# A change to a kernel

A Trainium2 kernel in raw Bass. Each change is traced through the code before it is run; then its result is given, and at the end why.

## The inputs

From the reference program:

~~~python
D_MODEL = 2048
BATCH = 1
SEQ = 256
DEPTH = 1
CHUNK = 64
D_MIX = D_MODEL
NORM_EPS = 1e-6
DSA_WIDTH = D_MIX // 2
DSA_HEAD_DIM = 128
DSA_HEADS = DSA_WIDTH // DSA_HEAD_DIM
IDX_HEADS = 16
IDX_DIM = 64
TOPK_MAX = 256
ROPE_THETA = 10000.0
RWKV_WIDTH = D_MIX - DSA_WIDTH
RWKV_HEAD_DIM = 64
RWKV_HEADS = RWKV_WIDTH // RWKV_HEAD_DIM
DECAY_LORA = 64
AICL_LORA = 64
GATE_LORA = 160
GN_EPS = 64e-5
N_GROUPS = 4
EXPERTS_PER_GROUP = 4
N_EXPERTS = N_GROUPS * EXPERTS_PER_GROUP
TOP_K_IN_GROUP = 2
D_EXPERT = 512
DSA_SPLITS = (DSA_WIDTH, DSA_WIDTH, DSA_WIDTH, IDX_HEADS * IDX_DIM, IDX_DIM, IDX_HEADS)
RWKV_SPLITS = (RWKV_WIDTH, DECAY_LORA, RWKV_WIDTH, RWKV_WIDTH, AICL_LORA, GATE_LORA)
DSA_COLS = sum(DSA_SPLITS)
RWKV_COLS = sum(RWKV_SPLITS)
IN_COLS = DSA_COLS + RWKV_COLS
A_HEADS = 8
A_EXPAND = 128
A_HEAD_V = 128
A_WIDTH = A_HEADS * A_EXPAND
A_CHUNK = 16
B_GROUPS = ((128, 1), (512, 4), (2048, 16))
B_HEADS_PER_GROUP = 4
B_HEAD_DIM = 64
C_WIDTH = 768
def setup_inputs(seed=0):
    out = dict(first_inputs(seed))
    for name, value in second_inputs(seed + 1).items():
        if name != "x":
            out[name + "_2"] = value
    return out
def setup_inputs(seed=0):
    import zlib
    import numpy as np
    out = dict(_drawn_inputs(seed))
    spreads = {}
    factors = {'q_gain': 7.277,
     'k_gain': 8.0,
     'k_k': 22.336,
     'k_a': 3.0,
     'ln_x_w': 6.824,
     'ln_x_b': 26.91,
     'b_route_group': 8.0,
     'b_route_expert': 29.315,
     'rel_bias_2': 49.662,
     'mix_norm_pre_2': 5.194,
     'mix_norm_post_2': 86.251,
     'b_gate_2': 37.926,
     'hgrn_norm_w_2': 53.989,
     'conv_b_2': 64.0,
     'conv_ln_g_2': 200.0,
     'conv_ln_b_2': 200.0,
     'mlp_norm_pre_2': 21.656,
     'mlp_norm_post_2': 88.651,
     'g_ffn': 4.797}
    for name, (base, spread) in spreads.items():
        noise = np.random.default_rng([zlib.crc32(name.encode()), seed]).standard_normal(out[name].shape)
        drawn = base * np.exp(spread * noise) if base else spread * noise
        out[name] = __import__('jax').numpy.asarray(drawn.astype(out[name].dtype))
    for name, factor in factors.items():
        out[name] = (out[name] * factor).astype(out[name].dtype)
    return out
~~~

## The kernel

This version passes the check below. Parts that the changes do not touch are left out, as marked.

~~~python
from contextlib import ExitStack
import numpy as np
import concourse.bass as bass
from concourse import mybir
F32 = mybir.dt.float32
F32R = mybir.dt.float32r
U32 = mybir.dt.uint32
ALU = mybir.AluOpType
ACT = mybir.ActivationFunctionType
AX = mybir.AxisListType
P = 128
D = 2048
S = 256
T = S // P
KT = D // P
RING = 8
FEW = 4
KC = 4
KT_HALF = KT // 2
NB = 512
# ... lines 21 to 29 left out
IN1 = DSA_COLS + RW_COLS
# ... lines 31 to 43 left out
W2 = IN2 // 16
# ... lines 45 to 66 left out
        block = u // (2 * h) == w // (2 * h)
# ... lines 68 to 77 left out
    half = width // 2
    inv = np.float32(10000.0) ** (-np.arange(half, dtype=np.float32) * np.float32(2.0 / width))
    ang = (np.arange(S, dtype=np.float32)[:, None] * inv[None, :]).astype(np.float32)
    both = np.stack([np.cos(ang.astype(np.float64)), np.sin(ang.astype(np.float64))])
# ... lines 82 to 110 left out
class Steps:
    def __init__(self, engine, sem):
        self.engine, self.sem, self.n = engine, sem, 0
    def __call__(self, ins):
        self.n += 1
        ins.then_inc(self.sem, 1)
        self.engine.wait_ge(self.sem, self.n)
        return ins
class Ring:
    def __init__(self, nc, sem, buf):
        self.buf = buf
        self.full = [sem(f"slot{i}_full") for i in range(RING)]
        self.free = [sem(f"slot{i}_free") for i in range(RING)]
        self.loads, self.uses = [0] * RING, [0] * RING
# ... lines 125 to 127 left out
    def load(self, sp, slot, src, k, cols=NB, view=None, split_out=None):
        if split_out is None:
            sp.wait_ge(self.free[slot], k)
        else:
            sp.wait_ge(*split_out)
        dst = (self.buf if view is None else view)[:, slot, :, 0:cols]
        sp.dma_start(dst, src).then_inc(self.full[slot], 16)
    def first(self, sp, src, slots=RING, begin=0, view=None, split_out=lambda j: None):
# ... lines 136 to 139 left out
    def rest(self, sp, src, iters, body, split, slots=RING, beside=lambda i, j: None, at_last=lambda: None):
# ... lines 141 to 153 left out
    def done(self, engine, j, i, body, slots=RING):
        engine.wait_ge(self.free[j % slots], i * (body // slots) + (self.uses[j % slots] + j // slots + 2))
    def used(self, iters, body, slots=RING):
# ... lines 157 to 160 left out
    def __init__(self, stage, ring, act, body, ready=None, slots=RING, width=NB, view=None, align=512):
        self.view = ring.buf if view is None else view
        self.ring, self.act, self.body, self.nc = ring, act, body, stage.chip.nc
        self.ready, self.slots = ready is not None, slots
        self.w = [stage.sb(f"w_{n}", [P, 4, self.HALF, width], F32R, align) for n in ("hi", "lo")]
        self.a = ready if self.ready else [stage.sb(f"a_{n}", [P, KT, S], F32R, align) for n in ("hi", "lo")]
        self.hi_done, self.lo_done, self.half_used, self.act_hi, self.act_lo = (
            stage.sem(n) for n in ("hi_done", "lo_done", "half_used", "act_hi", "act_lo"))
# ... lines 169 to 171 left out
    def begin_scalar(self, sc, cols=lambda j: NB):
# ... lines 173 to 177 left out
    def begin_vector(self, ve, cols=lambda j: NB):
# ... lines 179 to 195 left out
    def chunks(self, make, engine, i, first, last, cols=lambda j: NB):
# ... lines 197 to 202 left out
    def done(self, engine, j, i=0):
# ... lines 204 to 206 left out
    def last_in(self, slot, i=0):
        return self.out_of_ring(self.body - self.slots + slot, i)
    def half_done(self, engine, j):
        engine.wait_ge(self.half_used, j + 3)
    def hi_half(self, sc, j, half, i, cols=NB):
        ring, slot = self.ring, j % self.slots
# ... lines 213 to 220 left out
    def hi(self, sc, j, i, cols=NB):
        for half in range(2):
            self.hi_half(sc, j, half, i, cols)
    def lo_half(self, ve, j, half, i, cols=NB):
# ... lines 225 to 228 left out
    def lo(self, ve, j, i, cols=NB):
        for half in range(2):
            self.lo_half(ve, j, half, i, cols)
    def use_half(self, pe, j, half, out, parts, k0, first, last, cols=NB, tiles=T, i=0):
# ... lines 233 to 243 left out
    def use(self, pe, j, i, out, parts, k0, first, last, cols=NB, tiles=T):
        if not self.ready:
            pe.wait_ge(self.act_lo, k0 // KC + 1)
        for half in range(2):
            self.use_half(pe, j, half, out, parts, k0, first and half == 0, last and half == 1, cols, tiles, i)
# ... lines 249 to 265 left out
class Chip:
    def __init__(self, nc, ctx, dram):
        self.nc, self.dram = nc, dram
        self.psum = ctx.enter_context(nc.psum_tensor("psum", [P, 8, 512], F32))
        self.const = ctx.enter_context(nc.sbuf_tensor("const", [P, MAIN], F32))
        self.ring = Ring(nc, lambda n: ctx.enter_context(nc.semaphore(n)),
                         ctx.enter_context(nc.sbuf_tensor("ring", [P, RING, KC, NB], F32)))
        self.cols = ctx.enter_context(nc.sbuf_tensor("cols", [P, P], F32))
        self.warm = ctx.enter_context(nc.sbuf_tensor("warm", [P, 1], F32))
    def c(self, name):
        at, n = COL[name]
        return self.const[:, at:at + n]
    def warm_root(self):
        self.nc.scalar.activation(self.warm[:], self.c("ones")[:, 0:1], ACT.Sqrt)
class Stage:
    def __init__(self, chip, name):
        self.chip, self.name, self.ctx, self.sems = chip, name, ExitStack(), []
# ... lines 283 to 290 left out
    def sb(self, name, shape, dt=F32, align=32):
        return self.ctx.enter_context(self.chip.nc.sbuf_tensor(f"{self.name}_{name}", shape, dt, align_bytes=align))
    def sem(self, name):
        self.sems.append(self.chip.nc.alloc_semaphore(f"{self.name}_{name}"))
        return self.sems[-1]
# ... lines 296 to 300 left out
        self.chip, self.x, self.squares, self.sums, self.zero, self.split, self.gain = chip, x, squares, sums, zero, split, gain
# ... lines 302 to 312 left out
    def sync(self, sp):
        src = self.chip.dram["x"][0].rearrange("(t p) n -> t p n", p=P)
        for t in range(T):
            sp.dma_start(self.x[:, t], src[t]).then_inc(self.x_in[t], 16)
    def pool(self, po):
        self.chip.nc.gpsimd.memset(self.zero, 0.0).then_inc(self.cleared, 1)
# ... lines 319 to 321 left out
        for name, (at, n) in CC.items():
# ... lines 323 to 378 left out
        nc, step = self.chip.nc, Steps(ve, self.dve)
# ... lines 380 to 384 left out
CC = {}
# ... lines 386 to 388 left out
    CC[_k] = (_n, _r)
# ... lines 390 to 392 left out
    def __init__(self, chip, st, x, y, sums, out, gain, shift=None):
        self.chip, self.x, self.y, self.sums, self.out, self.gain, self.shift = chip, x, y, sums, out, gain, shift
        self.mean, self.rs, self.tmp = (st.sb(f"n_{n}", [P, T]) for n in ("mean", "rs", "tmp"))
        self.dve, self.asked, self.rooted, self.scaled, self.turned, self.left, self.left2 = (
            st.sem(f"n_{n}") for n in ("dve", "asked", "rooted", "scaled", "turned", "left", "left2"))
        self.groups = KT // 2
# ... lines 399 to 403 left out
        nc, step = self.chip.nc, Steps(ve, self.dve)
# ... lines 405 to 408 left out
        at = slice(q * NB, (q + 1) * NB)
# ... lines 410 to 412 left out
    def tensor(self, pe):
        nc = self.chip.nc
        for g in range(self.groups):
            pe.wait_ge(self.scaled, T * (g // 2 + 1))
            if g >= 6:
                pe.wait_ge((self.left, self.left2)[g % 2], (g - 6) // 2 + 1)
            turn(nc, pe, self.bank(g), self.chip.c("ident"),
                 [self.y[:, t, k * P:(k + 1) * P] for k in (2 * g, 2 * g + 1) for t in range(T)], self.turned)
# ... lines 421 to 453 left out
class Modulation:
    def __init__(self, chip, ctx):
        nc = chip.nc
        self.chip, self.used, self.loaded, self.left, self.start = chip, 0, 0, 0, 0
        self.row = ctx.enter_context(nc.sbuf_tensor("ada_row", [P, NB], F32))
        self.copied, self.stored = (ctx.enter_context(nc.semaphore(f"ada_{n}")) for n in ("copied", "stored"))
        at = CC["c_2"][0]
        self.c = lambda k: chip.cols[:, at + k:at + k + 1].broadcast_to([P, 32])
        self.bank = lambda part: chip.psum[:, 7]
    def source(self, i, j):
# ... lines 464 to 470 stand in the diff
        self.spent, self.summed = st.sem("spent"), st.sem("summed")
        self.units = 2 * self.SPARE
    def unit(self, u):
        group, k = divmod(u, KT)
# ... lines 475 to 481 stand in the diff
            group, part, half, k = self.unit(u)
            yield max(0, self.spare_tick(u - 3) + 1)
            if u >= 3:
                sp.wait_ge(self.spent, u - 2)
            at = part * D + half * (D // 2)
            sp.dma_start(self.tiles[u % 3], w[k * P:(k + 1) * P, at:at + D // 2]).then_inc(self.filled[u % 3], 16)
    def spare_vector(self, ve):
        nc, at = self.chip.nc, CC["c_2"][0]
        for u in range(self.units):
            group, part, half, k = self.unit(u)
            yield self.spare_tick(u)
            total, c = self.totals[group % 2], self.chip.cols[:, at + k:at + k + 1]
# ... lines 494 to 504 left out
    def spare_tensor(self, pe):
# ... lines 506 to 514 left out
                mm = nc.tensor.matmul(self.bank(part)[32 * b:32 * b + 32], self.chip.c("ones")[:, 0:32],
                                      self.totals[group % 2][:, n * NB:(n + 1) * NB], start=True, stop=True)
            mm.then_inc(self.summed, 1)
    def spare_scalar(self, sc):
        for part in range(self.SPARE // KT):
# ... lines 520 to 523 left out
        self.used = self.loaded = self.SPARE
    def begin(self):
        ring = self.chip.ring
        self.loads, self.uses, self.start = list(ring.loads), list(ring.uses), self.loaded
        self.loaded += RING
    def end(self, upto):
        ring, n = self.chip.ring, (upto - self.start) // RING
        ring.loads, ring.uses = [x + n - 1 for x in self.loads], [x + n for x in self.uses]
    def load(self, sp, upto):
        for j in range(self.loaded, upto):
            self.chip.ring.load(sp, j % RING, self.source(0, 0), self.loads[j % RING] + (j - self.start) // RING)
            self.loaded += 1
    def use(self, pe, n):
        ring, nc = self.chip.ring, self.chip.nc
# ... lines 538 to 544 left out
    def product(self, pe, j, tile):
        part, k = divmod(j, KT)
        for b in range(4):
            mm = self.chip.nc.tensor.matmul(self.bank(part)[32 * b:32 * b + 32], self.c(k), tile[:, b],
                                            start=(k == 0), stop=(k == KT - 1))
        return mm
# ... lines 551 to 555 left out
        part, nc = self.left, self.chip.nc
# ... lines 557 to 570 left out
        self.chip, self.k, self.kk = chip, kt, x1[:, 1].rearrange("p (t n) -> p t n", t=T)
# ... lines 572 to 578 left out
        self.stored = [st.sem(f"stored{n}") for n in range(2)]
# ... lines 580 to 583 left out
        at = DSA_COLS + a
# ... lines 585 to 588 left out
        at = 2 * T * AW
# ... lines 590 to 593 left out
    def pool(self, po):
        self.chip.nc.gpsimd.memset(self.ups[LW:P], 0.0).then_inc(self.padded, 1)
# ... lines 596 to 618 left out
        nc, step = self.chip.nc, Steps(ve, self.dve)
# ... lines 620 to 650 left out
def rwkv(chip, mixT, x1, vt, kt, bonus, ada, ahead):
    nc, d, bank = chip.nc, chip.dram, chip.psum
# ... lines 653 to 656 left out
    half = lambda i: slice(H * i, H * i + H)
    heads = lambda a: a.rearrange("p t (h c) -> p t h c", h=RH)
    with Stage(chip, "rw") as st:
# ... lines 660 to 665 left out
        norm, newton = (st.sb(n, [P, T, RH]) for n in ("norm", "newton"))
# ... lines 667 to 669 left out
        part = lambda i, n=1: vt[:] if i == 2 else pool_[:, 2048 * place[i]:2048 * (place[i] + n)]
# ... lines 671 to 703 left out
        at, mu_of = ahead.before, ahead.mu
        with nc.Block() as block:
            @block.sync
            def _(sp):
# ... lines 708 to 711 left out
                sp.dma_start(rate_row, row(d["k_a"])).then_inc(rate_in, 16)
# ... lines 713 to 716 left out
                chip.ring.first(sp, ada.source, 4)
# ... lines 718 to 724 stand in the diff
                sp.wait_ge(bonus_made, 2)
                sp.dma_start(mu_v, mu_of(2 * AW + LW, AW)).then_inc(v_in, 16)
            @block.gpsimd
            def _(po):
                step = Steps(po, pool_dve)
                po.wait_ge(masks_in, 16)
                eye = over(mask("rw_ident"), 1, SLOT)
                po.wait_ge(ready, 3)
                nc.gpsimd.tensor_copy(NT.rearrange("p (m n) -> p m n", n=H), eye).then_inc(nt_set, 1)
                po.wait_ge(v_in, 48)
# ... lines 735 to 887 left out
            def _(pe):
# ... lines 889 to 1002 left out
                for i in range(FILLS):
                    if i + 1 < FILLS:
                        make_x(i + 1)
# ... lines 1006 to 1012 stand in the diff
                    t, hp = divmod(g, 2)
# ... lines 1014 to 1088 left out
                    mm.then_inc(yo, 1)
# ... lines 1090 to 1104 stand in the diff
        norm, stat, newton = (st.sb(n, [P, T, RH]) for n in ("norm", "stat", "newton"))
# ... lines 1106 to 1108 left out
        with nc.Block() as block:
            @block.sync
            def _(sp):
                sp.dma_start(lnr[:, 0], row(d["ln_x_w"])).then_inc(rows_in, 16)
# ... lines 1113 to 1132 stand in the diff
                def turn_rows():
# ... lines 1134 to 1144 left out
                for j in range(body):
                    b, c = ORDER_OUT[j]
                    if j == turns_at:
                        turn_rows()
                    if c == 0 and b >= 2:
# ... lines 1150 to 1159 stand in the diff
                for q in range(2):
# ... lines 1161 to 1169 left out
                                   bank[:, 4 + g % 3].rearrange("p (k s) -> p k s", k=2)).then_inc(moved, 1)
# ... lines 1171 to 1181 stand in the diff
                lo = lambda first, end: split.chunks(split.lo, ve, 0, first, end)
                def leave(b):
                    split.done(ve, last(b))
                    n = slice(b * NB, (b + 1) * NB)
                    nc.vector.tensor_tensor(x1[:, :, n], x1[:, :, n], bank[:, pair(b)], ALU.add).then_inc(left, 1)
# ... lines 1187 to 1214 left out
                for j in range(5, body + 2):
                    if j < body:
                        lo(j, j + 1)
                    if j - 2 in [last(b) for b in range(D // NB)]:
                        if j - 2 == last(0):
# ... lines 1220 to 1228 stand in the diff
BOTH = 3
LOW = (0, SLOTS + CAP[3], SLOTS + CAP[3] + P, SLOTS)
class RouteInputs:
    def __init__(self, chip, st):
        self.d = chip.dram
        self.w, self.b = st.sb("w", [P, KT, NG + NE]), st.sb("b", [P, NG + NE])
        self.masks = st.sb("masks", [P, NCONST - RT0])
        self.w_in, self.b_in, self.masks_in = (st.sem(n) for n in ("w_in", "b_in", "masks_in"))
    def load(self, sp):
        w, b, d = self.w, self.b, self.d
        sp.dma_start(w[:, :, 0:NG], d["w_route_group"][0].rearrange("(k p) n -> p k n", p=P)).then_inc(self.w_in, 16)
        sp.dma_start(w[:, :, NG:], d["w_route_expert"][0].rearrange("(k p) n -> p k n", p=P)).then_inc(self.w_in, 16)
        sp.dma_start(b[:, 0:NG], row(d["b_route_group"])).then_inc(self.b_in, 16)
        sp.dma_start(b[:, NG:], row(d["b_route_expert"])).then_inc(self.b_in, 16)
        sp.dma_start(self.masks[:], d["consts"][:, RT0:NCONST]).then_inc(self.masks_in, 16)
def normed_parts(chip, name, x, y, parts, gain, ada, inputs):
    nc, bank = chip.nc, chip.psum
    with Stage(chip, name) as st:
        mean, scale, tmp = st.sb("mean", [P, T]), st.sb("scale", [P, T]), st.sb("tmp", [P, T])
        summed, dve, asked, rooted, scaled, turned, hi_made, lo_made = (
            st.sem(n) for n in ("summed", "dve", "asked", "rooted", "scaled", "turned", "hi_made", "lo_made"))
        groups = KT // 2
        src = lambda k: bank[:, k // 2 % 4, k % 2 * S:(k % 2 + 1) * S]
        with nc.Block() as block:
# ... lines 1253 to 1259 stand in the diff
                    nc.scalar.activation(y[:, t], x[:, t], ACT.Square, accum_out=mean[:, t:t + 1]).then_inc(summed, 1)
# ... lines 1261 to 1292 left out
class Routing:
    def __init__(self, ctx, nc):
        sb = lambda n, s, dt=F32, align=32: ctx.enter_context(nc.sbuf_tensor(f"rt_{n}", s, dt, align_bytes=align))
        self.order = sb("order", [P, NG], mybir.dt.int32)
        self.share, self.slot_share = sb("share", [P, T, EPG]), sb("slot_share", [P, NG, EPG])
        self.parts = [sb(f"a_{n}", [P, KT, S], F32R, ALIGN) for n in ("hi", "lo")]
        self.slot_parts = sb("s", [P, KT, T * PITCH], F32R)
# ... lines 1300 to 1303 left out
        at = group[ROUNDS[s][0]] * EPG + ROUNDS[s][1]
        return source(q // KC, at, q % KC) if is_up else source(2, at, q)
    return chunk
def route(chip, y, rt, back, gain, ada, inputs, source):
    nc, d, bank = chip.nc, chip.dram, chip.psum
    N = NG + NE
    with Stage(chip, "route") as st:
        w, b, masks, w_in, b_in, masks_in = inputs.w, inputs.b, inputs.masks, inputs.w_in, inputs.b_in, inputs.masks_in
        w_parts = [st.sb(f"w_{n}", [P, KT, N], F32R) for n in ("hi", "lo")]
# ... lines 1313 to 1317 left out
        big, kept, share = st.sb("big", [P, T, 8]), st.sb("kept", [P, T, 8]), st.sb("share", [P, T])
# ... lines 1319 to 1321 left out
        ahead, orders = st.sb("ahead", [P, T, NG]), st.sb("orders", [P, NG])
        slots = st.sb("slots", [P, T, SLOTS], F32R)
        exact = slots[:].bitcast(F32)
        y_hi, y_lo = (st.sb(f"y_{n}", [P, T, D], F32R) for n in ("hi", "lo"))
# ... lines 1326 to 1334 left out
        spare = (5, 6, 7, 0)
        gather = lambda k: bank[:, spare[k % 4], 0:SLOTS]
        with nc.Block() as block:
            @block.sync
            def _(sp):
                sp.wait_ge(ordered, 1)
                chip.ring.first(sp, expert_chunk(sp, rt, source))
            @block.tensor
            def _(pe):
# ... lines 1344 to 1349 left out
                pe.wait_ge(copied, 1)
                for t in range(T):
# ... lines 1352 to 1358 stand in the diff
                    nc.tensor.matmul(bank[:, 2, 0:NG], chip.c("ones"), pick[:, t], start=(t == 0), stop=(t == T - 1))
                nc.tensor.matmul(bank[:, 2, NG:2 * NG], mask("rt_ahead"), pick[:, 0], start=True, stop=True)
# ... lines 1361 to 1369 stand in the diff
                        pe.wait_ge(lo_made, k - 3)
                    for t in range(T):
                        for n, part in enumerate((y_hi, y_lo)):
# ... lines 1373 to 1501 left out
ROUNDS = ((1, 0), (1, 1), (1, 2), (1, 3), (2, 0), (2, 1), (2, 2), (2, 3),
          (3, 0), (0, 0), (3, 1), (0, 1), (3, 2), (0, 2), (3, 3), (0, 3))
N_UP, PAIRED, LAST = 8, 8, len(ROUNDS) - 1
# ... lines 1505 to 1511 left out
    both = "U0 t U1 d0 U2 d1 U3 d2 d3 U4 u0 U5 u1 U6 u2 U7 u3 u4 T u5 D0 u6 D1 u7 D2 D3"
# ... lines 1513 to 1521 left out
def experts(chip, x1, rt, back, he, sums, ada, mod, modc, squares, source, next_weights):
    nc, ring, bank, d = chip.nc, chip.ring, chip.psum, chip.dram
# ... lines 1524 to 1526 left out
    tiles = lambda s: T if rank(s) == 0 else 1
# ... lines 1528 to 1535 left out
        return 4 + (b % 2 if both(s) else b)
    ends = lambda s: rank(s) > 0 and ROUNDS[s][1] == EPG - 1
# ... lines 1538 to 1545 stand in the diff
            st.sem(n) for n in ("act_done", "he_done", "turned", "heT_hi", "heT_lo", "added", "placed", "returned"))
        below, gated, upped = (st.sem(n) for n in ("below", "gated", "upped"))
# ... lines 1548 to 1561 left out
        with nc.Block() as block:
# ... lines 1563 to 1571 stand in the diff
            def _(pe):
# ... lines 1573 to 1580 left out
                def down(s, b, j):
# ... lines 1582 to 1593 left out
                    split.use(pe, j, 0, lambda t: bank[0:wide(s), low(s, b) + t], he_parts(s), 0, True, True,
                              tiles=tiles(s))
# ... lines 1596 to 1682 left out
            def _(ve):
# ... lines 1684 to 1730 left out
                def give_back(s, b, low_bank):
# ... lines 1732 to 1734 left out
                        ve.wait_ge(added, 4 * last + b + 1)
# ... lines 1736 to 1750 stand in the diff
                        lo(0, j + 2, j + 3)
# ... lines 1752 to 1852 left out
                def step(i, e):
                    up(i, e, base(e), 0, n_up // 2)
                    pe.wait_ge(added, at(i, e, 4, 1))
                    turn_he(i, e - 1)
                    up(i, e, base(e), n_up // 2, n_up)
                    down(i, e, base(e) + n_up)
# ... lines 1859 to 1896 left out
                def step(i, e):
                    hi(i, base(e), 2, 4)
                    turned_hi(i, e)
                    hi(i, base(e), 4, 6)
                    f(i, e, base(e) + 3)
                    hi(i, base(e), 6, one + 2)
# ... lines 1903 to 2012 left out
    def __init__(self, *parts):
        self.now, self.parts = 0, [[part, next(part)] for part in parts]
# ... lines 2015 to 2023 left out
    def __init__(self, chip, st):
        self.slots = chip.ring.buf[:, FEW:].rearrange("p s k n -> p (s k n)")
        self.work = None
        self.tab, self.most, self.total = st.sb("tab", [BUCKETS + 1, BH]), st.sb("most", [P, 2, 1]), st.sb("total", [P, 2, 1])
# ... lines 2028 to 2034 left out
    def __init__(self, chip, st, rooms):
        self.chip = chip
        self.vec = tiled(rooms.flat(0, BH * BVEC), BVEC)
        self.tabw = tiled(rooms.flat(BH * BVEC, BH * P), P)[0:BUCKETS + 1]
        self.hot = tiled(rooms.flat(BH * BVEC + BH * P, len(GROUPS) * BVEC), BVEC)[0:BUCKETS + 1]
        self.tab = rooms.tab
        self.tab_in, self.dve, self.wide, self.made, self.vecs, self.stored = (
            st.sem(n) for n in ("tab_in", "tab_dve", "wide", "bias_made", "vecs", "rows_out"))
# ... lines 2043 to 2092 left out
    def sync(self, sp):
        d = self.chip.dram
        yield 0
        sp.dma_start(self.taps, d["conv_w_2"][0]).then_inc(self.taps_in, 16)
        yield self.start
        self.stored(sp, 4)
        for x, at in ((self.a, self.C0), (self.g, self.C0 + CW)):
            sp.dma_start(x, d["proj2"][:, at:at + CW].rearrange("(t p) n -> p t n", p=P)).then_inc(self.ag_in, 16)
# ... lines 2101 to 2419 left out
class DilatedAttention:
# ... lines 2421 to 2530 left out
    def vector(self, ve):
        nc, bank, n3, step = self.chip.nc, self.chip.psum, len(GROUPS), Steps(ve, self.dve)
        for m, (t, s) in enumerate(self.items):
# ... lines 2534 to 2547 left out
            step(nc.vector.reciprocal(self.total[:, m % 2], self.total[:, m % 2]))
            p = self.prob[:, m % 2, :, 0:keys]
            nc.vector.tensor_scalar(p, p, self.total[:, m % 2], None, ALU.mult).then_inc(self.normd, 1)
ROUNDS2 = D // NB
# ... lines 2552 to 2557 stand in the diff
    def __init__(self, chip, st, rooms, yT, part, post):
        self.chip, self.yT, self.post = chip, yT, post
        self.at = slice(part * D, (part + 1) * D)
        self.merged = yT[:].rearrange("p (t k) s -> p t (k s)", t=T)
# ... lines 2562 to 2567 left out
        (self.used, self.taken, self.dve, self.turned, self.m_hi, self.m_lo, self.row_in, self.rows_in, self.row_made,
         self.squared, self.left) = (
            st.sem(f"mg_{n}") for n in ("used", "taken", "dve", "turned", "m_hi", "m_lo", "row_in", "rows_in", "row_made",
                                        "squared", "left"))
    def wide(self, bank):
        return tiled(bank, S)
# ... lines 2574 to 2580 stand in the diff
    cols = lambda j: W2 if j < n_in * KC else NB
    rows = d["proj2"].rearrange("(t p) (b n) -> b p t n", p=P, n=W2)
    pair = lambda n: slice(n % 2 * T, n % 2 * T + T)
    of_span = lambda b: slice(2 * b, 2 * b + T)
    with Stage(chip, "mx") as st:
        split = Split(st, ring, yT, body, slots=FEW)
        norm = Normed(chip, st, x1, chip.ring.buf[:, FEW:FEW + T].rearrange("p t k n -> p t (k n)"), sums[:], yT, gain, shift)
# ... lines 2588 to 2591 left out
        rooms.work = early.enter_context(nc.sbuf_tensor("mx_work", [P, n_work], F32))
        evicted, b_in, b_hi, b_lo, b_used = (st.sem(n) for n in ("evicted", "b_in", "b_hi", "b_lo", "b_used"))
        stored = [st.sem(f"stored{n}") for n in range(2)]
        def in_dram(engine, n):
            for q in range(2):
                engine.wait_ge(stored[q], 16 * ((n + 1 - q) // 2))
        rows_ = BiasRows(chip, st, rooms)
        conv = Convolution(chip, st, rooms, yT, 34, in_dram)
        hg = Recurrence(chip, st, rooms, yT, conv.end, in_dram)
# ... lines 2601 to 2611 stand in the diff
                    if c == 0 and 0 <= g < GATES:
# ... lines 2613 to 2616 left out
                    if c == 0 and i == 0:
                        sp.wait_ge(da.ov_left, items)
                        in_dram(sp, n_in + 9)
                        mg.gates(sp, 0)
                        sp.dma_start(mg.row, row(d["mod"][0:1, mg.at])).then_inc(mg.row_in, 16)
# ... lines 2622 to 2627 left out
                    if c == 1 and i == 3:
                        sp.wait_ge(mg.taken, 3)
                        sp.dma_start(mg.bias, row(d["b_ada_2"][:, mg.at])).then_inc(mg.rows_in, 16)
                    if c == 1 and i == 4:
                        sp.wait_ge(mg.taken, 4)
                        sp.dma_start(mg.weight, row(d[mg.post])).then_inc(mg.rows_in, 16)
                    m = j + FEW
                    if m < body:
                        ap = weights(0, m)
                        ring.load(sp, m % FEW, ap, None, ap.shape[-1], split_out=split.out_of_ring(j))
                    tick()
                tick.rest()
# ... lines 2640 to 2648 stand in the diff
                    if c == half == 0 and n >= 2:
                        pe.wait_ge(evicted, n - 1)
                    if n == 0 and half == 0:
                        pe.wait_ge(split.act_lo, c + 1)
                    if c == half == 0 and gate:
                        pe.wait_ge(b_lo, n - n_in + 2)
# ... lines 2655 to 2659 left out
                def product(j, i, q, half):
# ... lines 2661 to 2673 left out
                def last_product(j, b, c, half):
                    if b == half == 0:
                        pe.wait_ge(mg.m_lo, c + 1)
                    if c == half == 0:
                        pe.wait_ge(mg.used, 3 * ROUNDS2 - 2 + min(b, 2))
# ... lines 2679 to 2684 left out
                def turn_merged(i):
# ... lines 2686 to 2691 stand in the diff
                              for k in range(2) for t in range(T)], mg.turned)
                split.begin_tensor(pe)
                norm.tensor(pe)
# ... lines 2695 to 2708 left out
            def _(sc):
                tick = Ticks(conv.scalar(sc), hg.scalar(sc), da.scalar(sc))
# ... lines 2711 to 2736 left out
                for j in range(body):
                    n, c = divmod(j, KC)
                    g = n - n_in + 1
                    for half in range(2):
# ... lines 2741 to 2769 left out
                        tick()
                tick.rest()
                chip.warm_root()
# ... lines 2773 to 2779 stand in the diff
                    nc.vector.tensor_tensor(x, x, bank[:, of_span(b)], ALU.mult).then_inc(mg.used, 1)
# ... lines 2781 to 2840 left out
class SparseAttention:
    A, B, C, E = 46, 68, 104, 156
# ... lines 2843 to 3207 left out
            def _(po):
                raw.pool(po)
                ahead.pool(po)
# ... lines 3211 to 3330 left out
def program(nc, d):
    src = load_order(d)
    with ExitStack() as ctx:
        chip = Chip(nc, ctx, d)
        gain = lambda n: chip.cols[:, CC[n][0]:CC[n][0] + KT]
        actT = ctx.enter_context(nc.sbuf_tensor("actT", [P, KT, S], F32))
        ada = Modulation(chip, ctx)
        x1 = ctx.enter_context(nc.sbuf_tensor("x1", [P, T, D], F32))
# ... lines 3339 to 3348 left out
        modc = ctx.enter_context(nc.sbuf_tensor("modc", [P, 6 * KT], F32))
        squares = ctx.enter_context(nc.sbuf_tensor("squares", [P, T, D // NB], F32))
        with ExitStack() as moe:
            rt = Routing(moe, nc)
            y = actT[:].rearrange("p (t k) s -> p t (k s)", t=T)
            with Stage(chip, "rin") as rin:
                inputs = RouteInputs(chip, rin)
# ... lines 3356 to 3368 stand in the diff
_INS = ["x", "g_mix", "w_in", "rwkv_shift_mix", "q_gain", "k_gain", "w0", "w_decay_up", "a0", "w_aicl_up",
        "w_gate_lora_up", "k_k", "k_a", "r_k", "ln_x_w", "ln_x_b", "w_out", "g_ffn", "w_route_group",
        "b_route_group", "w_route_expert", "b_route_expert", "w_e_gate", "w_e_up", "w_e_down", "c_2",
# ... lines 3372 to 3375 left out
def declare(nc, arrays):
    d = {n: nc.dram_tensor(f"in_{n}", a.shape, F32, kind="ExternalInput").ap() for n, a in arrays.items()}
    d["out"] = nc.dram_tensor("out_x", (1, S, D), F32, kind="ExternalOutput").ap()
    d["mod"] = nc.dram_tensor("mod", (2, 6 * D), F32, kind="Internal").ap()
    d["proj1"] = nc.dram_tensor("proj1", (S + 1, IN1), F32, kind="Internal").ap()
# ... lines 3381 to 3400 left out
~~~

## The check

Each version is built for the chip and then run in the instruction-level simulator with its race detector on. The run must end, and the outputs must be finite and agree with the reference within bounds. A version can fail by a data race, a semaphore race, a deadlock, NaN or inf, wrong values, a read of memory that it has not written, or a refusal by the build. The simulator fills memory that was never written with NaN and refuses most reads of bytes that still belong to an earlier tile.

## Change 1, to the kernel above

~~~diff
--- before.py
+++ after.py
@@ -464,7 +464,7 @@
         part, k = divmod(self.loaded + j, KT)
         w = self.chip.dram["w_ada_2"][0]
         return w[k * P:(k + 1) * P, part * D:(part + 1) * D].rearrange("p (b n) -> p b n", n=NB)
-    SPARE = 32
+    SPARE = 16
     def spares(self, st, tiles, totals, conditioned):
         self.tiles, self.totals, self.conditioned = tiles, totals, conditioned
         self.filled = [st.sem(f"filled{n}") for n in range(3)]
@@ -475,7 +475,7 @@
         part, half = divmod(group, 2)
         return group, part, half, k
     def spare_tick(self, u):
-        return 9 + 11 * u // 5 if u < 43 else 131 + 2 * (u - 43)
+        return 9 + 3 * u
     def spare_sync(self, sp):
         w = self.chip.dram["w_ada_2"][0]
         for u in range(self.units):
@@ -718,7 +718,7 @@
                 sp.dma_start(bonus_row, row(d["r_k"].rearrange("a h c -> a (h c)"))).then_inc(rk_in, 16)
                 chip.ring.first(sp, ada.source, RING, 4)
                 ada.begin()
-                ada.load(sp, 56)
+                ada.load(sp, 40)
                 sp.wait_ge(prod, 10)
                 sp.dma_start(tall(v), at(1, 2 * AW + LW, AW)).then_inc(v_in, 16)
                 sp.dma_start(tall(v_prev), at(0, 2 * AW + LW, AW)).then_inc(v_in, 16)
@@ -1006,7 +1006,7 @@
                     make_y(i)
                     if i in (0, 1, 2, 3):
                         ada.use(pe, 1)
-                pe.wait_ge(ada.copied, 3)
+                pe.wait_ge(ada.copied, 2)
                 pe.wait_ge(v_ready, 1)
                 pe.wait_ge(xs_left, FILLS)
                 for g in range(QUARTERS):
@@ -1090,15 +1090,14 @@
 ORDER_OUT = [(0, 0), (0, 1), (1, 0), (1, 1), (0, 2), (0, 3), (1, 2), (1, 3)] + [(b, c) for b in (2, 3) for c in range(KC)]
 def mix_output(chip, mixT, x1, vt, bonus, ada, weights, next_weights):
     nc, d, ring, bank = chip.nc, chip.dram, chip.ring, chip.psum
-    body, turns_at, spare = len(ORDER_OUT), 3, 8
+    body, turns_at, x_at = len(ORDER_OUT), 3, 8
     heads = lambda a: a.rearrange("p t (h c) -> p t h c", h=RH)
     tall = lambda a: a.rearrange("p (t n) -> p t n", t=T)
     y = tall(mixT[:, NH:].rearrange("p k s -> p (k s)"))
     gate, sq, v = tall(x1[:, 0]), tall(x1[:, 1]), tall(vt[:])
     pair = lambda b: slice((b % 2) * T, (b % 2) * T + T)
     last = lambda b: max(j for j, at in enumerate(ORDER_OUT) if at[0] == b)
-    spare_slot = lambda n: FEW + n % FEW
-    ada.end(56)
+    ada.end(40)
     with Stage(chip, "wout") as st:
         split = Split(st, ring, mixT, body, slots=FEW)
         lnr = st.sb("lnr", [P, 2, AW])
@@ -1113,20 +1112,17 @@
                 sp.dma_start(lnr[:, 1], row(d["ln_x_b"])).then_inc(rows_in, 16)
                 for j in range(body):
                     b, c = ORDER_OUT[j]
-                    if j == spare:
+                    if j == x_at:
                         sp.wait_ge(turned, 4)
                         sp.dma_start(x1[:], d["x"][0].rearrange("(t p) n -> p t n", p=P)).then_inc(x_in, 16)
+                        for s in range(FEW, RING):
+                            ring.load(sp, s, next_weights(0, s - FEW), ring.loads[s] + 1)
                     ring.load(sp, j % FEW, weights(0, b * KC + c), ring.loads[j % FEW] + 1,
                               split_out=split.out_of_ring(j - FEW) if j >= FEW else None)
-                    if j < spare:
-                        s = spare_slot(j)
-                        ring.load(sp, s, ada.source(0, j), ring.loads[s] + j // FEW + 1)
+                for s in range(FEW):
+                    ring.loads[s] += body // FEW
+                    ring.load(sp, s, next_weights(0, s + FEW), ring.loads[s] + 1, split_out=split.last_in(s))
                 for s in range(RING):
-                    ring.loads[s] += (body if s < FEW else spare) // FEW
-                ada.loaded += spare
-                for s in (4, 5, 6, 7, 0, 1, 2, 3):
-                    ring.load(sp, s, next_weights(0, s), ring.loads[s] + 1,
-                              split_out=split.last_in(s) if s < FEW else None)
                     ring.loads[s] += 1
             @block.tensor
             def _(pe):
@@ -1150,10 +1146,6 @@
                         pe.wait_ge(left, b - 1)
                     split.use(pe, j, 0, lambda t, b=b: bank[:, pair(b).start + t], split.parts,
                               c * KC, c == 0, c == KC - 1)
-                    if j < spare:
-                        s = spare_slot(j)
-                        pe.wait_ge(ring.full[s], 16 * (ring.uses[s] + j // FEW + 1))
-                        ada.product(pe, ada.used + j, ring.buf[:, s]).then_inc(ring.free[s], 1)
             @block.scalar
             def _(sc):
                 hi = lambda first, end: split.chunks(split.hi, sc, 0, first, end)
@@ -1171,11 +1163,7 @@
                 for q in range(2, KC):
                     sc.wait_ge(moved, 2 * (q - 1))
                     split.part_hi(q)
-                hi(5, spare + 3)
-                s = spare_slot(spare - 1)
-                sc.wait_ge(ring.free[s], ring.uses[s] + spare // FEW + 1)
-                ada.row_out(sc)
-                hi(spare + 3, body)
+                hi(5, body)
             @block.vector
             def _(ve):
                 step = Steps(ve, dve)
@@ -1220,9 +1208,6 @@
                             ve.wait_ge(x_in, 16)
                         leave(ORDER_OUT[j - 2][0])
         ring.used(1, body, FEW)
-        for s in range(FEW, RING):
-            ring.uses[s] += spare // FEW
-        ada.used += spare
 CAP, AT = (0, P, 86, 64), (0, 0, P, P + 86)
 SLOTS = AT[3] + CAP[3]
 PITCH, ALIGN = 280, 64
@@ -1253,7 +1238,6 @@
             @block.sync
             def _(sp):
                 inputs.load(sp)
-                ada.load(sp, 80)
             @block.scalar
             def _(sc):
                 for t in range(T):
@@ -1352,7 +1336,6 @@
                     mm = nc.tensor.transpose(bank[:, 1, t * N:(t + 1) * N], lgT[:, t * P:(t + 1) * P],
                                              chip.c("ident")[0:N, 0:N])
                 mm.then_inc(turned, 1)
-                ada.use(pe, 3)
                 pe.wait_ge(masks_in, 16)
                 pe.wait_ge(picked, 1)
                 for t in range(T):
@@ -1361,9 +1344,8 @@
                 nc.tensor.matmul(bank[:, 2, 2 * NG:3 * NG], chip.c("ones"), pick[:, 0], start=True, stop=False)
                 nc.tensor.matmul(bank[:, 2, 2 * NG:3 * NG], mask("rt_ahead"), pick[:, 1], start=False,
                                  stop=True).then_inc(counted, 1)
-                ada.use(pe, 5)
                 pe.wait_ge(slotted, 1)
-                pe.wait_ge(ada.copied, 5)
+                pe.wait_ge(ada.copied, 3)
                 pe.wait_ge(y_left, T)
                 def gather_in(k):
                     if k >= 4:
@@ -1538,8 +1520,8 @@
     with Stage(chip, "moe") as st:
         split = Split(st, ring, None, body, ready=rt.parts, align=ALIGN)
         heT = [st.sb(f"heT_{n}", [P, KC, S], F32R, ALIGN) for n in ("hi", "lo")]
-        n_mod = 5 * KT
-        mod_rows, mod_bias = (mod[0:n_mod, n * P:(n + 1) * P] for n in range(2))
+        n_sum, n_mod = 3 * KT, 5 * KT
+        mod_rows, mod_bias = (mod[0:r, n * P:(n + 1) * P] for n, r in enumerate((n_mod, n_sum)))
         mod_in, mod_dve, mod_turned, mod_made, squared = (
             st.sem(n) for n in ("mod_in", "mod_dve", "mod_turned", "mod_made", "squared"))
         act_done, he_done, turned, heT_hi, heT_lo, added, placed, returned = (
@@ -1563,9 +1545,11 @@
             @block.sync
             def _(sp):
                 chunk = expert_chunk(sp, rt, source)
-                sp.wait_ge(ada.stored, 16 * 5)
-                sp.dma_start(mod_rows, d["mod"][0:1, 0:5 * D].rearrange("a (r p) -> (a r) p", p=P)).then_inc(mod_in, 16)
-                sp.dma_start(mod_bias, d["b_ada_2"][:, 0:5 * D].rearrange("a (r p) -> (a r) p", p=P)).then_inc(mod_in, 16)
+                by_col = lambda a: a.rearrange("a (r p) -> (a r) p", p=P)
+                sp.wait_ge(ada.stored, 16 * 3)
+                sp.dma_start(mod_rows[0:n_sum], by_col(d["mod"][0:1, 0:3 * D])).then_inc(mod_in, 16)
+                sp.dma_start(mod_rows[n_sum:n_mod], by_col(d["b_ada_2"][:, 3 * D:5 * D])).then_inc(mod_in, 16)
+                sp.dma_start(mod_bias, by_col(d["b_ada_2"][:, 0:3 * D])).then_inc(mod_in, 16)
                 ring.rest(sp, chunk, 1, body, split)
                 ring.first(sp, next_weights, FEW, split_out=split.last_in)
             @block.tensor
@@ -1736,15 +1720,14 @@
                     nc.vector.tensor_tensor(x1[:, :, cols], x1[:, :, cols], bank[:, at:at + 2], ALU.add).then_inc(returned, 1)
                 step = Steps(ve, mod_dve)
                 def mod_sum():
-                    ve.wait_ge(mod_in, 32)
-                    step(nc.vector.tensor_tensor(mod_rows, mod_rows, mod_bias, ALU.add))
+                    ve.wait_ge(mod_in, 48)
+                    step(nc.vector.tensor_tensor(mod_rows[0:n_sum], mod_rows[0:n_sum], mod_bias, ALU.add))
                 def mod_columns():
                     ve.wait_ge(mod_turned, 1)
                     step(nc.vector.tensor_copy(modc[:, 0:n_mod], bank[:, 7, 0:n_mod]))
                     ve.sem_inc(mod_made, 1)
-                    for part, name in ((1, "mix_norm_pre_2"), (4, "mlp_norm_pre_2")):
-                        g, c0 = modc[:, part * KT:(part + 1) * KT], CC[name][0]
-                        step(nc.vector.scalar_tensor_tensor(g, g, 1.0, chip.cols[:, c0:c0 + KT], ALU.add, ALU.mult))
+                    g, c0 = modc[:, KT:2 * KT], CC["mix_norm_pre_2"][0]
+                    step(nc.vector.scalar_tensor_tensor(g, g, 1.0, chip.cols[:, c0:c0 + KT], ALU.add, ALU.mult))
                 lo(0, 0, 2)
                 for j, (s, is_up, q) in enumerate(CHUNKS):
                     if j + 2 < body:
@@ -2552,6 +2535,85 @@
 ABC0, WO0 = len(BLOCKS) + GATES, len(BLOCKS) + GATES + ROUNDS2
 RANGES = (0, 1, 3, 2)
 SPANS = ((0, GH), (GH, GH + 2), (GH + 2, KT))
+class LateModulation:
+    PARTS, UNITS = (3, 4), 2 * KT * (D // NB)
+    BEGIN, AGAIN, SUM, LAST, BACK = 4, 110, (54 * 2, 114 * 2), (110, 230), 232
+    def __init__(self, chip, st, x1, modc, norm, tile):
+        self.chip, self.x1, self.modc, self.norm = chip, x1, modc, norm
+        self.total, self.tiles = x1[:, 0], (x1[:, 1, 0:NB], tile)
+        free = chip.dram["proj1"][1:1 + S, GATES * NB:IN1].rearrange("(t p) n -> t p n", p=P)
+        room, w = IN1 - GATES * NB, D // 2
+        self.kept = [(x1[:, 0, 0:w], free[0, :, 0:w]), (x1[:, 0, w:D], free[1, :, 0:w]),
+                     (x1[:, 1, 0:room - w], free[0, :, w:room]),
+                     (x1[:, 1, room - w:NB], free[1, :, w:w + NB - (room - w)])]
+        self.sums = (chip.psum[:, 0, W2:W2 + KT], chip.psum[:, 6, 0:KT])
+        self.saved, self.spent, self.pooled, self.summed, self.dve, self.taken, self.back = (
+            st.sem(f"late_{n}") for n in ("saved", "spent", "pooled", "summed", "dve", "taken", "back"))
+        self.filled = [st.sem(f"late_filled{n}") for n in range(2)]
+    def unit(self, u):
+        part, rest_ = divmod(u, self.UNITS // 2)
+        k, b = divmod(rest_, D // NB)
+        return part, k, b
+    def tick(self, u):
+        half = self.UNITS // 2
+        return (self.BEGIN if u < half else self.AGAIN) + 3 * (u % half) // 2
+    def sync(self, sp):
+        w = self.chip.dram["w_ada_2"][0]
+        yield 1
+        for here, there in self.kept:
+            sp.dma_start(there, here).then_inc(self.saved, 16)
+        for u in range(self.UNITS):
+            part, k, b = self.unit(u)
+            at = self.PARTS[part] * D + b * NB
+            yield self.tick(u)
+            if u == 0:
+                sp.wait_ge(self.saved, 64)
+                sp.wait_ge(self.norm.scaled, T * KC)
+            if u >= 2:
+                sp.wait_ge(self.spent, u - 1)
+            sp.dma_start(self.tiles[u % 2], w[k * P:(k + 1) * P, at:at + NB]).then_inc(self.filled[u % 2], 16)
+        yield self.BACK
+        sp.wait_ge(self.summed, 2)
+        for here, there in self.kept:
+            sp.dma_start(here, there).then_inc(self.back, 16)
+    def pool(self, po):
+        nc, step, c0 = self.chip.nc, Steps(po, self.pooled), CC["c_2"][0]
+        po.wait_ge(self.saved, 64)
+        po.wait_ge(self.norm.scaled, T * KC)
+        for u in range(self.UNITS):
+            part, k, b = self.unit(u)
+            c, x, total = self.chip.cols[:, c0 + k:c0 + k + 1], self.tiles[u % 2], self.total[:, b * NB:(b + 1) * NB]
+            if part and k == b == 0:
+                po.wait_ge(self.summed, 1)
+            po.wait_ge(self.filled[u % 2], 16 * (u // 2 + 1))
+            if k == 0:
+                step(nc.gpsimd.tensor_scalar(total, x, c, None, ALU.mult))
+            else:
+                step(nc.gpsimd.tensor_scalar(x, x, c, None, ALU.mult))
+                step(nc.gpsimd.tensor_tensor(total, total, x, ALU.add))
+            po.sem_inc(self.spent, 1)
+    def tensor(self, pe, evicted, da):
+        for n in range(2):
+            yield self.SUM[n]
+            pe.wait_ge(self.spent, (n + 1) * self.UNITS // 2)
+            if n == 0:
+                pe.wait_ge(evicted, self.SUM[n] // 2 // KC)
+            else:
+                pe.wait_ge(da.ov_left, len(da.items))
+            for k in range(KT):
+                mm = self.chip.nc.tensor.matmul(self.sums[n][:, k:k + 1], self.total[:, k * P:(k + 1) * P],
+                                                self.chip.c("ones")[:, 0:1], start=True, stop=True)
+            mm.then_inc(self.summed, 1)
+    def vector(self, ve):
+        nc, step = self.chip.nc, Steps(ve, self.dve)
+        part = lambda n: self.modc[:, n * KT:(n + 1) * KT]
+        for n, p in enumerate(self.PARTS):
+            yield self.LAST[n]
+            ve.wait_ge(self.summed, n + 1)
+            nc.vector.tensor_tensor(part(p), part(p), self.sums[n], ALU.add).then_inc(self.taken, 1)
+            ve.wait_ge(self.taken, n + 1)
+        g, c0 = part(4), CC["mlp_norm_pre_2"][0]
+        step(nc.vector.scalar_tensor_tensor(g, g, 1.0, self.chip.cols[:, c0:c0 + KT], ALU.add, ALU.mult))
 def gate_rows(d, g):
     return d["proj1"][1:1 + S, g * NB:(g + 1) * NB].rearrange("(t p) n -> p t n", p=P)
 class Merge:
@@ -2574,7 +2636,7 @@
     def gates(self, sp, i):
         for b in range(3):
             sp.dma_start(self.gate[i % 2][b], gate_rows(self.chip.dram, b * ROUNDS2 + i)).then_inc(self.gates_in[i % 2], 16)
-def second_mixers(chip, x1, yT, gain, shift, sums, squares, weights, next_weights):
+def second_mixers(chip, x1, yT, gain, shift, sums, squares, weights, next_weights, modc, spare_row):
     nc, ring, d, bank = chip.nc, chip.ring, chip.dram, chip.psum
     n_in = len(BLOCKS)
     body = (WO0 + ROUNDS2) * KC
@@ -2601,11 +2663,12 @@
         da = DilatedAttention(chip, st, rooms, yT, hg.after + 16, in_dram)
         early.close()
         mg = Merge(chip, st, rooms, yT, 2, "mix_norm_post_2")
+        late = LateModulation(chip, st, x1, modc, norm, spare_row)
         items = len(da.items)
         with nc.Block() as block:
             @block.sync
             def _(sp):
-                tick = Ticks(rows_.sync(sp), conv.sync(sp), hg.sync(sp, rows_), da.sync(sp, hg))
+                tick = Ticks(rows_.sync(sp), conv.sync(sp), hg.sync(sp, rows_), da.sync(sp, hg), late.sync(sp))
                 for j in range(body):
                     n, c = divmod(j, KC)
                     g, i = n - n_in + 1, n - ABC0
@@ -2640,9 +2703,14 @@
                 for n in range(FEW):
                     ring.loads[n] += body // FEW - 1
                 ring.first(sp, next_weights, FEW, split_out=split.last_in)
+                sp.wait_ge(late.back, 64)
+            @block.gpsimd
+            def _(po):
+                late.pool(po)
             @block.tensor
             def _(pe):
-                tick = Ticks(rows_.tensor(pe), conv.tensor(pe, rows_), hg.tensor(pe, conv), da.tensor(pe, hg))
+                tick = Ticks(rows_.tensor(pe), conv.tensor(pe, rows_), hg.tensor(pe, conv), da.tensor(pe, hg),
+                             late.tensor(pe, evicted, da))
                 def stream(j, n, c, half):
                     gate, width = n >= n_in, cols(j)
                     to = lambda t: bank[:, pair(n).start + t, 0:width]
@@ -2686,6 +2754,8 @@
                     pe.wait_ge(mg.taken, i + 1)
                     if i:
                         pe.wait_ge(mg.m_lo, i)
+                    else:
+                        pe.wait_ge(late.taken, 2)
                     for g in range(2):
                         turn(nc, pe, bank[:, 6 + g], chip.c("ident"),
                              [mg.merged[:, t, (4 * i + 2 * g + k) * P:(4 * i + 2 * g + k + 1) * P]
@@ -2773,7 +2843,7 @@
                 square(ROUNDS2 - 1)
             @block.vector
             def _(ve):
-                tick = Ticks(rows_.vector(ve), conv.vector(ve), hg.vector(ve), da.vector(ve))
+                tick = Ticks(rows_.vector(ve), conv.vector(ve), hg.vector(ve), da.vector(ve), late.vector(ve))
                 step = Steps(ve, mg.dve)
                 def product(i, b):
                     x = mg.gate[i % 2][b]
@@ -3356,13 +3426,13 @@
                 normed_parts(chip, "norm_ffn", x1, y, rt.parts, gain("g_ffn"), ada, inputs)
                 he, sums = y[:, 0, 0:T * FE].rearrange("p (t n) -> p t n", t=T), y[:, 1]
                 back = y[:, 0, T * FE:T * FE + (NG - 1) * S].rearrange("p (r s) -> p r s", s=S)
-                ada.end(80)
+                ada.end(48)
                 route(chip, y, rt, back, gain("g_ffn"), ada, inputs, src["moe"])
             experts(chip, x1, rt, back, he, sums, ada, y[:, 0, D - 2 * P:], modc, squares, src["moe"], src["stream"])
         with ExitStack() as second:
             part = lambda j: modc[:, j * KT:(j + 1) * KT]
             squares2 = second.enter_context(nc.sbuf_tensor("squares2", [P, T, D // NB], F32))
-            second_mixers(chip, x1, actT, part(1), part(0), squares, squares2, src["stream"], src["mlp"])
+            second_mixers(chip, x1, actT, part(1), part(0), squares, squares2, src["stream"], src["mlp"], modc, ada.row[:])
             h2T = second.enter_context(nc.sbuf_tensor("h2T", [P, KT, S], F32))
             y2 = actT[:].rearrange("p (t k) s -> p t (k s)", t=T)
             feed_forward(chip, h2T, y2, src["mlp"], 2, x1, squares2, part(4), part(3), 5, "mlp_norm_post_2")
~~~

### Trace

1. Hunks in diff order.
 - `SPARE` 32 to 16: spare units 64 to 32. `spare_tick` becomes 9+3u.
 - rwkv sync: `ada.load(sp, 40)`. PE waits `ada.copied` 2.
 - `mix_output`: spare products, their ring loads, `row_out` and the `uses`/`used` updates go. `ada.end(40)`. Slots 4..7 load at j=8 from `next_weights(0, s - FEW)`, slots 0..3 at the end from `next_weights(0, s + FEW)`.
 - `normed_parts`: `ada.load(sp, 80)` goes. `route`: uses of 3 and 5 go, `copied` 3.
 - `experts`: 48 rows summed, rows 48..79 receive the bias alone, `mod_in` 48, one gain.
 - `LateModulation`: DMA, GpSimd, PE and DVE work on x1, `ada.row`, `proj1`, `modc`, PSUM banks 0 and 6.
 - program: `ada.end(48)` and two new arguments.

2. Spares. `units = 2 * SPARE` = 32. The context `group, k = divmod(u, KT)` and `part, half = divmod(group, 2)` give groups 0 and 1, so part 0 only. `SPARE // KT` = 1 scalar copy, and `used = loaded = 16`. Ticks run 9, 12, ..., 102, where the old schedule reached 171. The three tiles still take u%3, with `spent` at u-2. The range stays inside the old one, so this place is sound on the printed lines.

3. rwkv modulation. `begin` sets start 16, loaded 24; `load(40)` adds units 24..39. With the eight from 16 that is 24 units (16..39), as before (32..55). Part 1 is units 16..31 and part 2 begins with 32..39. Row copies: one spare, one for part 1, so `copied` 2 is attainable. `ada.end(40)`: n = 24//8 = 3, loads +2, uses +3, identical to the old (56-32)//8. Question: does the half-finished part 2 survive in bank 7 through `mix_output`? Its printed banks are `pair(b)` 0..3 and `4 + g % 3`, so bank 7 keeps units 32..39.

4. Ring counters in `mix_output`. Slots 4..7 get no spare loads now and their `uses` update is gone too, so loading at `ring.loads[s] + 1` follows the third use. Slots 0..3 gain body//FEW = 16//4 = 4, load once more behind `split.last_in(s)`, and the last loop adds 1 to all eight. Counts agree.

5. What do those loads hold? Next comes the remainder of part 2, units 40..47. `ada.begin()` adds RING to `loaded` with no load of its own, and the old `normed_parts` loaded only 72..79 after it. Units 64..71 had to come from the eight `next_weights` loads at the end of `mix_output`; the old `ada.loaded += spare` directly before them fits `next_weights` being `ada.source`, which computes `divmod(self.loaded + j, KT)`. The call itself is left out, but no other printed load can supply them.

6. Slot mapping. `Modulation.load` puts unit j in `j % RING`. The old loop put `next_weights(0, s)` in slot s: with loaded 64, unit 64+s in slot s, and 64 % 8 = 0, the same rule. So the unchanged consumer `use` (body left out) must read unit j from slot j%8, because in rwkv it consumed units written by `load` under that rule, and in the old norm stage 64..71 and in the old `route` 72..79 likewise.
 New code, loaded 40:
 - slot 4: `next_weights(0, 0)`, unit 40, k=8.
 - slot 5: unit 41. Slot 7: unit 43, k=11.
 - slot 0: `next_weights(0, 4)`, unit 44, k=12.
 - slot 3: `next_weights(0, 7)`, unit 47, k=15.
 The consumer begins at used 40, slot 0, since 40 % 8 = 0.

7. Could something compensate? `product` takes `self.c(k)` from the unit number, so unit 40 pairs column c(8) with slot 0, which holds w rows for k=12; unit 44 pairs c(12) with slot 4, which holds rows for k=8. The diff touches neither `use` nor `product`, and both 64 and 40 are multiples of 8, so no offset in `used` or `start` differs between old and new. All eight slots have loaded before use, each with its own full semaphore, so nothing hangs, races or reads unwritten bytes. The sum for part 2 has its last eight terms crossed: c(8..11) against W(12..15) and the reverse.

8. Is part 2 consumed? `Merge(chip, st, rooms, yT, 2, "mix_norm_post_2")` reads `d["mod"][0:1, mg.at]`, the part 2 row, as a factor with the post-norm weight. Half of the contraction is wrong, so that row is finite but wrong across all 2048 columns, and it reaches the output.

9. `normed_parts` and `route`. Eight units remain, all loaded; `end(48)`: n = (48-40)//8 = 1, loads +0, uses +1. The third row copy makes `copied` 3 attainable, and bank 7 becomes free for `gather`. The `row_out` calls in these stages are left out.

10. `experts`. `stored` 48 covers three rows. Three DMAs raise `mod_in` and the wait is for the full 48, so no partial count is trusted. The add covers partitions 0..47 from partition 0 on both inputs; rows 48..79 are written by the bias DMA. Parts 3 and 4 of `modc` then hold bias only, and part 4's gain is deferred to `LateModulation.vector`.

11. `LateModulation` bytes. GATES*NB with 12 gates is 6144 and IN1 is 7536, so `room` is 1392. Kept pieces: 1024, 1024, 368 and 144 columns (to 1168), disjoint and inside. Overwriting x1 waits `saved` 64 and `norm.scaled` 8. Tiles alternate with `spent` u-1, and GpSimd steps on its own semaphore between dependent instructions, as the Trainium skill asks for Pool instructions across cores. GpSimd touches SBUF only. The restore waits `summed` 2 and sync ends at `back` 64.

12. PSUM of the late sums. At tick 108 (two per j) PE waits `evicted` 13, so bank 0's unit 12 is out; sums sit at column W2, beside the block. Question: may unit 14 write bank 0 while DVE reads the sums? No printed wait in `stream` names `late.taken`; the Trainium skill says two engines on one bank and quadrant collide. The DVE split loop and the ScalarE eviction loop that could order them are left out, so this remains open. The bank 6 sum is closed by `pe.wait_ge(late.taken, 2)` before `turn_merged(0)`.

13. Weighing. The crossed slots of steps 6 and 7 happen on every schedule and raise no error by themselves. The bank 0 overlap is only possible and rests on unseen lines. Counters, waits and space otherwise agree. The forecast is a run that ends with finite outputs that disagree with the reference, through the gate row of part 2.

Verdict before the run: it gives wrong values (chance of passing: 10 in 100).

### Result

The version failed with a data race.

~~~text
PsumBankConflict: PSUM bank conflict (core 0): DVE READ(psum) and the earlier PE WRITE(psum) both use PSUM bank 0, partitions 0-31, and nothing orders them: the earlier instruction is PE instruction #9256 and engine DVE is only synchronized with PE instructions through #9208.
Prior Instruction I-18395 :  PE Matmult out=[dt.float32@psum_set:[[4096, 128], [1, 496]]] in=[dt.float32r@mx_w_lo_set+1024:[[4096, 128], [1, 496]], dt.float32r@mx_a_hi_set+512:[[4096, 128], [1, 128]]] start_tensor_calc=False stop_tensor_calc=False tile_size=(128, 128) tile_position=(0, 0) 
Current Instruction I-22936 : DVE TensorTensor wait:S[mx_late_summed]>=1 out=[dt.float32@modc_set+48:[[96, 128], [1, 16]]] in=[dt.float32@modc_set+48:[[96, 128], [1, 16]], dt.float32@psum_set+496:[[4096, 128], [1, 16]]] op=AluOpType.add  update:S[mx_late_taken]++1
~~~

## Trying a fix

Step 12's open question is the fault: PE #9256, unit 14, writes bank 0 while DVE, synchronized through #9208, reads `psum_set+496`. Unit 14 must await `late.taken`. Steps 6 and 7's crossed slots are mended too, and any later DVE use of `x1` now awaits `late.back`.

~~~diff
--- before.py
+++ after.py
@@ -1117,10 +1117,10 @@
                         sp.dma_start(x1[:], d["x"][0].rearrange("(t p) n -> p t n", p=P)).then_inc(x_in, 16)
                         for s in range(FEW, RING):
-                            ring.load(sp, s, next_weights(0, s - FEW), ring.loads[s] + 1)
+                            ring.load(sp, s, next_weights(0, s), ring.loads[s] + 1)
                     ring.load(sp, j % FEW, weights(0, b * KC + c), ring.loads[j % FEW] + 1,
                               split_out=split.out_of_ring(j - FEW) if j >= FEW else None)
                 for s in range(FEW):
                     ring.loads[s] += body // FEW
-                    ring.load(sp, s, next_weights(0, s + FEW), ring.loads[s] + 1, split_out=split.last_in(s))
+                    ring.load(sp, s, next_weights(0, s), ring.loads[s] + 1, split_out=split.last_in(s))
                 for s in range(RING):
                     ring.loads[s] += 1
@@ -2615,4 +2615,6 @@
         g, c0 = part(4), CC["mlp_norm_pre_2"][0]
         step(nc.vector.scalar_tensor_tensor(g, g, 1.0, self.chip.cols[:, c0:c0 + KT], ALU.add, ALU.mult))
+        yield self.BACK + 20
+        ve.wait_ge(self.back, 64)
 def gate_rows(d, g):
     return d["proj1"][1:1 + S, g * NB:(g + 1) * NB].rearrange("(t p) n -> p t n", p=P)
@@ -2717,4 +2719,6 @@
                     if c == half == 0 and n >= 2:
                         pe.wait_ge(evicted, n - 1)
+                    if c == half == 0 and n == late.SUM[0] // 2 // KC + 1:
+                        pe.wait_ge(late.taken, 1)
                     if n == 0 and half == 0:
                         pe.wait_ge(split.act_lo, c + 1)
~~~

Unit 14 cannot start before DVE has taken the first sums, and DVE needs PE only through #9208 for that, so no cycle closes. Slot s again holds unit 40 + s. The wait at tick 252 stands after the restore at 232 and before chunk 131. A deadlock in left-out lines, or another fault behind the first, remains the risk. Chance of passing: 72 in 100.

The patched version passed the check.

The run confirms that the patched version passes, though it was not run on a chip. The `late.taken` wait cures the bank fault. The `late.back` wait is a guess at left-out lines and may be more order than needed: it holds DVE at tick 252 until the restore has landed. "Chunk 131" also rests on left-out `BLOCKS`, and "unit 14" in the cause is likely. Neither the slot hunks nor that wait was tested alone.

## Why change 1 failed

The deciding rule is the Trainium skill's PSUM page: engines conflict by bank and quadrant, not by address. It measured PE writes against VectorE reads at disjoint columns: overlap in time raises `PSUM_COLLISION` and gives mostly wrong data. A chip can therefore give wrong data whenever the two overlap; not run. Before the change no late sums stood in bank 0, so the `evicted` waits covered the stream's own reuse of it.

The trace in hindsight. Step 12 stood at the fault and asked the right question, then left it open, and step 13 ranked it as "only possible". Two printed lines decide more than that. The wait before the sums and the wait before unit 14 ask for the same `evicted` value, 13, so the second adds no order. The only printed wait on `late.taken` in PE's code is the 2 in `turn_merged`, far later. A detector needs no actual overlap, only a missing order, and it stopped in this stage, before outputs were compared. Wrong values should thus have ranked behind it. Step 13's "Counters, waits and space otherwise agree" also went too far: the printed code waits for `late.back` only at the end of `sync`, and step 11 did not ask whether DVE uses `x1` before that. The lines that would settle this are left out.

Steps 6 and 7 are consistent with the printed code: if `next_weights` is `ada.source`, as step 5 infers, the failing version put unit 40 in slot 4 and unit 44 in slot 0. In the patched version `next_weights(0, s)` restores slot j % 8. That the crossed slots alone would give wrong values is likely, not run. The counts n = 3 in `end(40)` (step 3) and, with 12 gates, `room` = 1392 (step 11) hold.

To carry over. When a change parks a result in unused columns of a PSUM bank that another loop keeps rotating through, check that the loop's next access to that bank and quadrant from another engine is ordered after the read, by a wait on the reader's semaphore or by a chain of waits that passes through the reader. Disjoint columns do not separate engines, and a wait for a value that the same engine has already waited for, on a semaphore not lowered or cleared since, adds no order.
